# A change to a kernel

A Trainium2 kernel in Tile for eight cores. Each change is traced through the code before it is run; then its result is given, and at the end why.

## The inputs

From the reference program:

~~~python
D_MODEL = 1024
BATCH = 1
SEQ = 512
DEPTH = 2
GRID_W = 64
CTX_LEN = 256
N_MIXERS = 4
NORM_EPS = 1e-6
ROPE_THETA = 10000.0
HEAD_DIM = 64
BLOCK = 128
NEG_INF = -1e30
DIFF_HEADS = D_MODEL // (2 * HEAD_DIM)
DIFF_V_DIM = 2 * HEAD_DIM
DIFF_QK_WIDTH = 2 * DIFF_HEADS * HEAD_DIM
DIFF_V_WIDTH = DIFF_HEADS * DIFF_V_DIM
SHORT_CONV_W = 3
WIN_Q_HEADS = D_MODEL // HEAD_DIM
WIN_KV_HEADS = 4
WIN_GROUP = WIN_Q_HEADS // WIN_KV_HEADS
WINDOW = 128
SPAN = BLOCK + 2 * WINDOW
CONF_CONV_W = 31
D_FF = -(-(8 * D_MODEL) // (3 * 256)) * 256
kernel_name = "hybrid_interleaved_diffusion_block"
_drawn_inputs = setup_float32
def setup_float32(seed: int = 0) -> dict:
    key = jax.random.key(0)
    keys = iter(jax.random.split(key, 48))
    def nrm(shape, std):
        return jax.random.normal(next(keys), shape, jnp.float32) * std
    def gain(shape):
        return 1.0 + nrm(shape, 0.05)
    d = D_MODEL
    n_a, n_b, n_c, n_d = (_n_layers_of(k) for k in range(N_MIXERS))
    return {
        "x": nrm((BATCH, SEQ, d), 1.0),
        "c": nrm((BATCH, d), 1.0),
        "ctx": nrm((BATCH, CTX_LEN, d), 1.0),
        "c_ctx": nrm((d,), 1.0),
        "ada_w": nrm((DEPTH, d, 6 * d), 0.5 * d ** -0.5),
        "ada_b": nrm((DEPTH, 6 * d), 0.02),
        "norm1": gain((DEPTH, d)),
        "norm2": gain((DEPTH, d)),
        "ffn_w_gate_up": nrm((DEPTH, d, 2 * D_FF), d ** -0.5),
        "ffn_w_down": nrm((DEPTH, D_FF, d), D_FF ** -0.5),
        "diff_w_qkv": nrm((n_a, d, 2 * DIFF_QK_WIDTH + DIFF_V_WIDTH), d ** -0.5),
        "diff_w_o": nrm((n_a, DIFF_V_WIDTH, d), DIFF_V_WIDTH ** -0.5),
        "diff_q_norm": gain((n_a, HEAD_DIM)),
        "diff_k_norm": gain((n_a, HEAD_DIM)),
        "diff_lam_q1": nrm((n_a, HEAD_DIM), 0.1),
        "diff_lam_k1": nrm((n_a, HEAD_DIM), 0.1),
        "diff_lam_q2": nrm((n_a, HEAD_DIM), 0.1),
        "diff_lam_k2": nrm((n_a, HEAD_DIM), 0.1),
        "diff_subln": gain((n_a, DIFF_V_DIM)),
        "sc_w_in": nrm((n_b, d, 3 * d), d ** -0.5),
        "sc_conv_w": nrm((n_b, SHORT_CONV_W, d), SHORT_CONV_W ** -0.5),
        "sc_w_out": nrm((n_b, d, d), d ** -0.5),
        "win_w_qkv": nrm((n_c, d, (WIN_Q_HEADS + 2 * WIN_KV_HEADS) * HEAD_DIM), d ** -0.5),
        "win_w_o": nrm((n_c, d, d), d ** -0.5),
        "win_q_norm": gain((n_c, HEAD_DIM)),
        "win_k_norm": gain((n_c, HEAD_DIM)),
        "win_sink": nrm((n_c, WIN_Q_HEADS), 0.5),
        "cf_w_pw1": nrm((n_d, d, 2 * d), d ** -0.5),
        "cf_b_pw1": nrm((n_d, 2 * d), 0.01),
        "cf_dw_w": nrm((n_d, CONF_CONV_W, d), CONF_CONV_W ** -0.5),
        "cf_dw_b": nrm((n_d, d), 0.01),
        "cf_ln_g": gain((n_d, d)),
        "cf_ln_b": nrm((n_d, d), 0.01),
        "cf_w_pw2": nrm((n_d, d, d), d ** -0.5),
        "cf_b_pw2": nrm((n_d, d), 0.01),
    }
def setup_float32(seed=0):
    import zlib
    import numpy as np
    out = dict(_drawn_inputs(seed))
    spreads = {}
    factors = {'diff_q_norm': 8.0,
     'diff_k_norm': 8.0,
     'diff_lam_q1': 200.0,
     'diff_lam_k1': 3.383,
     'diff_lam_q2': 3.51,
     'diff_subln': 4.124,
     'norm2': 3.703}
    for name, (base, spread) in spreads.items():
        noise = np.random.default_rng([zlib.crc32(name.encode()), seed]).standard_normal(out[name].shape)
        drawn = base * np.exp(spread * noise) if base else spread * noise
        out[name] = jnp.asarray(drawn.astype(out[name].dtype))
    for name, factor in factors.items():
        out[name] = (out[name] * factor).astype(out[name].dtype)
    return out
def setup_inputs():
    return {k: jnp.asarray(v).astype(jnp.bfloat16) for k, v in setup_float32(0).items()}
~~~

## The kernel

This version passes the check below. Parts that the changes do not touch are left out, as marked.

~~~python
from contextlib import ExitStack
import math
import numpy as np
import ml_dtypes
import concourse.bass as bass
from concourse import mybir
BF = mybir.dt.bfloat16
F32 = mybir.dt.float32
HF = mybir.dt.float16
ACT = mybir.ActivationFunctionType
ALU = mybir.AluOpType
AX = mybir.AxisListType
ENG = mybir.EngineType
NOSYNC = mybir.DependencyInfo(mybir.DependencyClass.NoSync, mybir.DependencyReason.DATA)
SYNC = mybir.DependencyInfo(mybir.DependencyClass.Sync, mybir.DependencyReason.DATA)
P = 128
NC = 8
GROUPS = [list(range(NC))]
EPS = 1e-6
LAM_INIT = 0.2
TAB_LE = "natural_log_exp_and_others"
TAB_SILU = "silu_and_others"
def input_shard_spec():
    return {"ffn_w_down": (None, ("core_a", "core_b", "hbm"), None)}
def _const_tables():
    m = np.zeros((P, 4, P), np.float32)
    m[:, 0] = np.eye(P)
    for i in range(P):
        if ((i % 64) // 16) % 2 == 0:
            m[i + 16, 1, i] = -1.0
        else:
            m[i - 16, 1, i] = 1.0
    m[:64, 2, :64] = 1.0
    m[64:, 2, 64:] = 1.0
    m[:, 3] = 1.0
    inv = 10000.0 ** (-np.arange(16, dtype=np.float64) / 16)
    ang = np.zeros((P, 64))
    for p in range(P):
        ang[p] = np.arange(64) * inv[p % 16]
    cs = np.stack([np.cos(ang), np.sin(ang)], axis=1).astype(np.float32)
    return m.astype(ml_dtypes.bfloat16), cs
def kernel(tc, ins, outs):
    with tc.manual_schedule(engines={ENG.PE}):
        _body(tc, ins, outs)
def _body(tc, ins, outs):
    nc = tc.nc
    out = outs[0]
    cm_np, ct_np = _const_tables()
    cm_d = nc.inline_tensor(cm_np, name="constmats")
    ct_d = nc.inline_tensor(ct_np, name="ropetab")
    es = ExitStack()
    sb = es.enter_context(tc.sbuf_pool(name="sb", bufs=1))
    pg = es.enter_context(tc.psum_pool(name="pg", bufs=2))
    sp_cm = tc.sbuf_pool(name="sp", bufs=1)
    pools = [sp_cm.__enter__()]
    def T(shape, dt, name):
        return pools[0].tile(shape, dt, name=name, tag=name)
    def K(shape, dt, name):
        return sb.tile(shape, dt, name=name)
    def after(inst, prev, kind=NOSYNC):
        tc.add_manual_dep(inst.ins, prev.ins.name, kind, reason="order")
    gates = {}
    def gate(name, inst):
        for l in gates.get(name, ()):
            after(l, inst, SYNC)
    queue = []
    def ld(dst, src, win=None, lim=3):
        l = nc.sync.dma_start(out=dst, in_=src)
        if queue:
            after(l, queue[-1])
        if len(queue) >= lim:
            after(l, queue[-lim], SYNC)
        queue.append(l)
        if win:
            gates.setdefault(win, []).append(l)
        return l
# ... lines 77 to 117 stand in the diff
    for h in range(8):
        a_src = ins["ada_w"][bass.ds(pid // 4, 1), h * 128:(h + 1) * 128, bass.ds((pid % 4) * 1536, 1536)]
        ld(ada1[:, h:h + 1, :], a_src.rearrange("o k c -> (o k) c"))
    wo = K([P, 8, 1024], BF, "wo")
    for h in range(8):
        ld(wo[:, h:h + 1, :], kp(ins["diff_w_o"][0][h * P:(h + 1) * P, :]))
    wgu, wd = [], []
    def load_ffn(l, win=None):
        g = K([P, 8, 704], BF, f"wgu{l}")
        for j in range(4):
            for q in range(2):
                ld(g[:, 2 * j:2 * j + 2, q * 352:(q + 1) * 352],
                   kp(ins["ffn_w_gate_up"][l][256 * j:256 * j + 256, bass.ds(pid * 352 + q * 2816, 352)]), win)
        d = K([P, 3, 1024], BF, f"wd{l}")
        for j in range(3):
            w = 96 if j == 2 else 128
            ld(d[0:w, j, :], ins["ffn_w_down"][l][j * P:j * P + w, :], win)
        wgu.append(g)
        wd.append(d)
    load_ffn(0, "O")
    win = K([P, 8, 384], BF, "win")
    for j in range(3):
        for q in range(2):
            ld(win[:, 4 * q:4 * q + 4, j * 128:(j + 1) * 128], kp(ins["sc_w_in"][0][512 * q:512 * q + 512, bass.ds(pid * 128 + j * 1024, 128)]), "A")
    wout = K([P, 8, 1024], BF, "wout")
    for h in range(8):
        ld(wout[:, h:h + 1, :], kp(ins["sc_w_out"][0][h * P:(h + 1) * P, :]), "A")
    load_ffn(1, "B")
    ident, perm, bones, ones = (cm[:, j, :] for j in range(4))
    epst = K([P, 2], F32, "epst")
    nc.vector.memset(epst[:, 0:1], EPS)
    nc.vector.memset(epst[:, 1:2], -math.log(8.0))
    zz = K([P, 512], BF, "zz")
    nc.vector.memset(zz[:], 0.0)
    def warm(n, w=512):
        pw = pg.tile([P, 512], F32, name="pw", tag="bk")
        for _ in range(n):
            nc.tensor.matmul(pw[:, 0:w], lhsT=zz[:, 0:P], rhs=zz[:, 0:w], start=True, stop=True)
    def gather(dst, src, pat="R p f -> S p R f"):
        with tc.collective(replica_groups=GROUPS, shared_outs=[dst], sems=1) as cc:
            (s,) = cc.sems
            inc = cc.remote_dma_broadcast_einops(dst, src, remote_sem=s, repeat=pat)
            cc.wait_inc(s, inc, acquire=[dst])
            return cc.last_trigger
    def alltoall(dst, src):
        with tc.collective(replica_groups=GROUPS, shared_outs=[dst], sems=1) as cc:
            (s,) = cc.sems
            inc = cc.remote_dma_broadcast_einops(dst, src, remote_sem=s, rearrange="R p S f -> S p R f")
            cc.wait_inc(s, inc, acquire=[dst])
            return cc.last_trigger
# ... lines 168 to 182 stand in the diff
                                 start=(k == 0), stop=(k == 7))
# ... lines 184 to 336 stand in the diff
                st[i] = dict(sm=T([P, 8], F32, f"sm{i}"), dd=T([P, 2, P], BF, f"dd{i}"), e=[])
            sm = st[i]["sm"]
            S = pb.tile([P, 1024], F32, name="S", tag="S")
            for lo, hi in ((0, 512), (512, 768)):
                nc.tensor.matmul(S[:, lo:hi], lhsT=qT[64 * m:64 * m + 64, i * P:(i + 1) * P], rhs=kT[64 * m:64 * m + 64, lo:hi],
                                 start=True, stop=True)
            nc.vector.tensor_reduce(out=sm[:, m:m + 1], in_=S[:, 0:768], axis=AX.X, op=ALU.max, negate=True)
# ... lines 344 to 354 stand in the diff
                for m in range(2):
                    nc.tensor.matmul(pt[:, kt * P:(kt + 1) * P], lhsT=st[i]["e"][m][:, kt * P:(kt + 1) * P], rhs=st[i]["dd"][:, m, :],
                                     start=(m == 0), stop=(m == 1))
            at = T([P, 6, P], BF, f"at{i}")
            st[i]["at"] = at
            atf = at[:].rearrange("p k q -> p (k q)")
# ... lines 361 to 371 stand in the diff
            nc.tensor.matmul(pos[:, 0:256], lhsT=ones, rhs=osq[:, c], start=True, stop=True)
# ... lines 373 to 407 stand in the diff
        onorm(1)
        nc.vector.tensor_tensor(out=mod[:].rearrange("p a b c -> p (a b c)"), in0=mB[:].rearrange("p r j -> p (r j)"), in1=abT, op=ALU.add)
        for l in range(2):
            nc.vector.scalar_tensor_tensor(out=S2[:, l, :], in0=mod[:, l, 4, :], scalar=1.0, in1=n2T[:, 8 * l:8 * l + 8], op0=ALU.add, op1=ALU.mult)
        nc.vector.scalar_tensor_tensor(out=S1b[:], in0=mod[:, 1, 1, :], scalar=1.0, in1=n1T[:, 8:16], op0=ALU.add, op1=ALU.mult)
    sp_cm.__exit__(None, None, None)
    pools[0] = es.enter_context(tc.sbuf_pool(name="sl", bufs=1, reuse_waits="tile"))
    oall = K([P, 8, 64], BF, "oall")
    trig = alltoall(oall[:], oTn[:].rearrange("p (s t) -> p s t", s=8))
    gate("O", trig)
    pf = es.enter_context(tc.psum_pool(name="pf", bufs=6, reuse_waits="tile"))
    def fb(name, dt=F32, shape=None):
        return pf.tile(shape or [P, 512], dt, name=name, tag="bk")
    last_exp = [None]
    tables = []
    class Norm:
        def __init__(self, h, nm):
            self.h, self.nm, self.n = h, nm, 0
            self.sq = T([P, 8, 64], BF, "nsq")
            self.pss = pg.tile([P, 512], F32, name="nss", tag="bk")
        def square(self, f):
            nc.scalar.activation(self.sq[:, f:f + 2, :], self.h[:, f:f + 2, :], ACT.Square)
        def add(self, f):
            for k in (f, f + 1):
                nc.tensor.matmul(self.pss[:, 0:64], lhsT=ones, rhs=self.sq[:, k, :], start=(self.n == 0), stop=(self.n == 7))
                self.n += 1
        def send(self, S, sh):
            h = self.h
            r = T([P, 64], F32, "nr")
            ln = nc.scalar.activation(r[:], self.pss[:, 0:64], ACT.Ln, bias=epst[:, 0:1], scale=1.0 / 1024)
            if tables:
                after(ln, tables[-1])
            last_exp[0] = nc.scalar.activation(r[:], r[:], ACT.Exp, scale=-0.5)
            pieces = [(0, 2), (2, 4), (4, 8)]
            dst = [T([P, 8, hi - lo, 64], BF, f"nag{lo}") for lo, hi in pieces]
            ta = [T([P, hi - lo, 64], F32, f"nt{lo}") for lo, hi in pieces]
            aa = [T([P, hi - lo, 64], BF, f"na{lo}") for lo, hi in pieces]
            with tc.collective(replica_groups=GROUPS, shared_outs=[t[:] for t in dst], sems=len(pieces)) as cc:
                incs = []
                for q, (lo, hi) in enumerate(pieces):
                    nc.vector.tensor_tensor(out=ta[q][:], in0=h[:, lo:hi, :], in1=r[:].unsqueeze(1).broadcast_to([P, hi - lo, 64]), op=ALU.mult)
                    for f in range(lo, hi):
                        if q < 2 or f % 2:
                            nc.vector.tensor_scalar(out=aa[q][:, f - lo, :], in0=ta[q][:, f - lo, :], scalar1=S[:, f:f + 1],
                                                    scalar2=sh[:, f:f + 1], op0=ALU.mult, op1=ALU.add)
                        else:
                            last_exp[0] = nc.scalar.activation(aa[q][:, f - lo, :], ta[q][:, f - lo, :], ACT.Identity,
                                                               bias=sh[:, f:f + 1], scale=S[:, f:f + 1])
                    incs.append(cc.remote_dma_broadcast_einops(dst[q][:].rearrange("p r f t -> p r (f t)"),
                                                               aa[q][:].rearrange("p f t -> p (f t)"), remote_sem=cc.sems[q],
                                                               repeat="R p f -> S p R f"))
                self.trigger = cc.last_trigger
                for q in range(len(pieces)):
                    cc.wait_inc(cc.sems[q], incs[q], acquire=[dst[q][:].rearrange("p r f t -> p r (f t)")])
            return [(lo, hi, dst[q]) for q, (lo, hi) in enumerate(pieces)]
    def out_proj(w, act_in, hin, gate_, nm):
        hn = K([P, 8, 64], F32, "h" + nm)
        nrm = Norm(hn, nm)
        for f in range(0, 8, 2):
            py = fb("py" + nm, shape=[P, 2, 64])
            for q in range(2):
                for k in range(8):
                    nc.tensor.matmul(py[:, q, :], lhsT=w[:, k, (f + q) * P:(f + q + 1) * P], rhs=act_in[:, k, :], start=(k == 0), stop=(k == 7))
            for q in range(2):
                nc.vector.scalar_tensor_tensor(out=hn[:, f + q, :], in0=py[:, q, :], scalar=gate_[:, f + q:f + q + 1],
                                               in1=hin[:, f + q, :], op0=ALU.mult, op1=ALU.add)
            nrm.square(f)
            if f:
                nrm.add(f - 2)
        nrm.add(6)
        return hn, nrm
    COLS = [(0, 128), (128, 256), (256, 352)]
    def ffn(l, ag, finish):
        pgs = [fb(f"pgu{j}") for j in range(6)]
        act = []
        with tc.issue_after(last_exp[0].ins):
            pl = nc.scalar.preload_act_table_set(TAB_SILU)
        for lo, hi, t in ag:
            for j in (0, 3, 1, 4, 2, 5):
                c0, c1 = COLS[j % 3]
                o = 352 * (j // 3)
                for k in range(lo, hi):
                    nc.tensor.matmul(pgs[j][0:c1 - c0, :], lhsT=wgu[l][:, k, o + c0:o + c1], rhs=t[:, :, k - lo, :],
                                     start=(k == 0), stop=(k == 7))
        for j in range(3):
# ... lines 493 to 495 left out
            after(si, pl)
            a = T([P, 512], BF, f"act{j}")
            nc.vector.tensor_tensor(out=a[0:w], in0=sg[0:w], in1=pgs[3 + j][0:w], op=ALU.mult)
            act.append((a, w))
        g2 = mod[:, l, 5, :]
        if l == 0:
            with tc.issue_after(si.ins):
                tables.append(nc.scalar.preload_act_table_set(TAB_LE))
        pieces = [(0, 2), (2, 4), (4, 6), (6, 8)]
        snd = [T([P, 8, hi - lo, 64], BF, f"snd{lo}") for lo, hi in pieces]
        rcv = [T([P, 8, hi - lo, 64], BF, f"rcv{lo}") for lo, hi in pieces]
        def mm(pd, ft, j):
            a, w = act[j]
            nc.tensor.matmul(pd[:], lhsT=wd[l][0:w, j, ft * P:(ft + 1) * P], rhs=a[0:w], start=(j == 0), stop=(j == 2))
        def evac(pd, ft):
            q = ft // 2
            dst = snd[q][:, :, ft % 2, :]
            src = pd[:].rearrange("p (s t) -> p s t", s=8)
            if ft == 7:
                nc.scalar.activation(dst[:, 0:4, :], src[:, 0:4, :], ACT.Copy, scale=g2[:, ft:ft + 1])
                nc.vector.tensor_scalar(out=dst[:, 4:8, :], in0=src[:, 4:8, :], scalar1=g2[:, ft:ft + 1], scalar2=None, op0=ALU.mult)
            elif ft % 2 == 1:
                nc.scalar.activation(dst, src, ACT.Copy, scale=g2[:, ft:ft + 1])
            else:
                nc.vector.tensor_scalar(out=dst, in0=src, scalar1=g2[:, ft:ft + 1], scalar2=None, op0=ALU.mult)
        def summed(q):
            lo, hi = pieces[q]
            pr = fb("prs", shape=[P, hi - lo, 64])
            for r in range(8):
                nc.tensor.matmul(pr[:], lhsT=ident, rhs=rcv[q][:, r, :, :], start=(r == 0), stop=(r == 7))
            return pr
        with tc.collective(replica_groups=GROUPS, shared_outs=[t[:] for t in rcv], sems=len(pieces)) as cc:
            incs = []
            pds = [pg.tile([P, 512], F32, name="pd", tag="bk") for _ in range(2)]
            for ft in range(2):
                mm(pds[ft], ft, 0)
                mm(pds[ft], ft, 1)
            for ft in range(8):
                if ft < 2:
                    mm(pds[ft], ft, 2)
                    pd = pds[ft]
                else:
                    pd = fb("pd")
                    for j in range(3):
                        mm(pd, ft, j)
                evac(pd, ft)
                if ft % 2:
                    q = ft // 2
                    incs.append(cc.remote_dma_broadcast_einops(rcv[q][:].rearrange("p r f t -> p r (f t)"),
                                                               snd[q][:].rearrange("p s f t -> p s (f t)"), remote_sem=cc.sems[q],
                                                               rearrange="R p S f -> S p R f"))
# ... lines 547 to 550 left out
    h1, nrm = out_proj(wo, oall, h0, mod[:, 0, 2, :], "1")
    ag = nrm.send(S2[:, 0, :], mod[:, 0, 3, :])
    gate("A", nrm.trigger)
    warm(12)
    h2 = K([P, 8, 64], F32, "h2")
    nrm2 = []
    def fin0(q, piece, pr):
        lo, hi = piece
        if q == 0:
            nrm2.append(Norm(h2, "2"))
        nc.vector.tensor_tensor(out=h2[:, lo:hi, :], in0=pr[:], in1=h1[:, lo:hi, :], op=ALU.add)
        nrm2[0].square(lo)
        if q:
            nrm2[0].add(lo - 2)
        if q == 3:
            nrm2[0].add(lo)
    ffn(0, ag, fin0)
    ag = nrm2[0].send(S1b[:], mod[:, 1, 0, :])
    gate("B", nrm2[0].trigger)
    warm(10)
    pcv = [fb(f"pcv{j}") for j in range(3)]
    for lo, hi, t in ag:
        for j in (1, 2, 0):
            for k in range(lo, hi):
                nc.tensor.matmul(pcv[j][:], lhsT=win[:, k, j * P:(j + 1) * P], rhs=t[:, :, k - lo, :], start=(k == 0), stop=(k == 7))
    csb = T([P, 512], F32, "csb")
    nc.scalar.copy(csb[:], pcv[1][:])
# ... lines 578 to 580 left out
    nc.vector.tensor_tensor(out=cu[:, 1:513], in0=pcv[2][:], in1=csb[:], op=ALU.mult)
    bsb = T([P, 512], F32, "bsb")
    nc.scalar.copy(bsb[:], pcv[0][:])
    gg = T([P, 512], BF, "gg")
    for hf in range(2):
# ... lines 586 to 588 left out
        nc.vector.tensor_tensor(out=gg[:, 256 * hf:256 * hf + 256], in0=pcc[:, 0:256], in1=bsb[:, 256 * hf:256 * hf + 256], op=ALU.mult)
    gall = K([P, 8, 64], BF, "gall")
    alltoall(gall[:], gg[:].rearrange("p (s t) -> p s t", s=8))
    warm(5)
    h3, nrm = out_proj(wout, gall, h2, mod[:, 1, 2, :], "4")
    ag = nrm.send(S2[:, 1, :], mod[:, 1, 3, :])
    warm(12)
    hb = K([P, 8, 64], BF, "hb")
    oas = []
    def fin1(q, piece, pr):
        lo, hi = piece
        nc.vector.tensor_tensor(out=hb[:, lo:hi, :], in0=pr[:], in1=h3[:, lo:hi, :], op=ALU.add)
        pot = fb("pot", BF, [P, 1024])
        for k in range(lo, hi):
            nc.tensor.transpose(pot[0:64, (k - lo) * P:(k - lo + 1) * P], hb[:, k, :], ident)
# ... lines 604 to 606 left out
        oas.append((ob, oa))
    ffn(1, ag, fin1)
    with tc.collective(replica_groups=GROUPS, shared_outs=[oa[:] for _, oa in oas], sems=4) as cc:
        incs = []
        for q, (ob, oa) in enumerate(oas):
            incs.append(cc.remote_dma_broadcast_einops(oa[:], ob[:], remote_sem=cc.sems[q], repeat="R p f -> S p R f"))
        for q, (ob, oa) in enumerate(oas):
            cc.wait_inc(cc.sems[q], incs[q], acquire=[oa[:]])
    for q, (ob, oa) in enumerate(oas):
        nc.sync.dma_start(out=out[0, :, q * 256:(q + 1) * 256].rearrange("(r t) c -> t r c", r=8), in_=oa[:])
    es.close()
~~~

## The check

Each version is built for the chip and then run in the instruction-level simulator with its race detector on. The run must end, and the outputs must be finite and agree with the reference within bounds. A version can fail by a data race, a semaphore race, a deadlock, NaN or inf, wrong values, a read of memory that it has not written, or a refusal by the build. The simulator fills memory that was never written with NaN and refuses most reads of bytes that still belong to an earlier tile. Tile gives a tile its slot at its first write; tiles of one tag take their slots in the order in which the code first writes them, while other ready work may be reordered; a deadlock over slots is found when the kernel is built.

## Change 1, to the kernel above

~~~diff
--- before.py
+++ after.py
@@ -77,41 +77,39 @@
     def kp(src):
         return src.rearrange("(k p) c -> p k c", p=P)
     nc.scalar.preload_act_table_set(TAB_LE)
-    cc2 = T([P, 2, 8], BF, "cc2")
-    with nc.allow_non_contiguous_dma("conditioning vectors, features on partitions"):
-        nc.scalar.dma_start(out=cc2[:, 0, :], in_=ins["c"][0].rearrange("(k p) -> p k", p=P))
-        nc.scalar.dma_start(out=cc2[:, 1, :], in_=ins["c_ctx"][:].rearrange("(k p) -> p k", p=P))
     xa = T([P, 6, 1024], BF, "xa")
     cm = K([P, 4, P], BF, "cm")
     ada0 = T([P, 8, 256], BF, "ada0")
-    va = T([112, P], BF, "va")
+    va = T([P, P], BF, "va")
+    vb = T([24, P], BF, "vb")
     ct = T([P, 2, 64], F32, "ct")
+    wqkv = T([P, 8, 384], BF, "wqkv")
+    W = ins["diff_w_qkv"][0]
     xsrc = ins["x"][0].rearrange("(a p) c -> p a c", p=P)
-    ld(xa[:, 0:2, :], xsrc[:, 0:2, :], lim=99)
+    ld(xa[:, 0:1, :], xsrc[:, 0:1, :], lim=99)
+    nc.scalar.dma_start(out=va[112:120], in_=ins["c"][0].rearrange("(k p) -> k p", p=P))
+    nc.scalar.dma_start(out=va[120:128], in_=ins["c_ctx"][:].rearrange("(k p) -> k p", p=P))
+    nc.scalar.dma_start(out=cm[:], in_=cm_d[:])
+    nc.scalar.dma_start(out=va[0:16], in_=ins["norm1"].rearrange("l (k p) -> (l k) p", p=P))
+    nc.scalar.dma_start(out=va[16:112], in_=ins["ada_b"].rearrange("l (k p) -> (l k) p", p=P))
+    nc.scalar.dma_start(out=ct[:], in_=ct_d[:])
     pid = nc.sync.partition_id()
     ld(ada0[:], kp(ins["ada_w"][0][:, bass.ds(pid * 256, 256)]), lim=99)
+    ld(xa[:, 1:2, :], xsrc[:, 1:2, :], lim=99)
     ld(xa[:, 2:4, :], xsrc[:, 2:4, :], lim=99)
-    nc.gpsimd.dma_start(out=cm[:], in_=cm_d[:])
-    nc.gpsimd.dma_start(out=va[0:16], in_=ins["norm1"].rearrange("l (k p) -> (l k) p", p=P))
-    nc.gpsimd.dma_start(out=va[16:112], in_=ins["ada_b"].rearrange("l (k p) -> (l k) p", p=P))
-    nc.gpsimd.dma_start(out=ct[:], in_=ct_d[:])
-    wqkv = T([P, 8, 384], BF, "wqkv")
-    W = ins["diff_w_qkv"][0]
-    for j in range(2):
+    ld(vb[0:16], ins["norm2"].rearrange("l (k p) -> (l k) p", p=P), lim=99)
+    ld(vb[16:17], ins["diff_subln"][:], lim=99)
+    ld(vb[17:18].rearrange("o (a c) -> o a c", a=2), ins["diff_q_norm"][0:1, :].unsqueeze(1).broadcast_to([1, 2, 64]), lim=99)
+    ld(vb[18:19].rearrange("o (a c) -> o a c", a=2), ins["diff_k_norm"][0:1, :].unsqueeze(1).broadcast_to([1, 2, 64]), lim=99)
+    ld(vb[19:22], ins["sc_conv_w"][0][:, bass.ds(pid * P, P)], lim=99)
+    for j, n in enumerate(("diff_lam_q1", "diff_lam_q2", "diff_lam_k1", "diff_lam_k2")):
+        ld(vb[22 + j // 2:23 + j // 2, 64 * (j % 2):64 * (j % 2) + 64], ins[n][0:1, :], lim=99)
+    for j in (1, 0):
         for m in range(2):
             c0 = j * 128 + 64 * m
-            ld(wqkv[:, :, c0:c0 + 64], kp(W[:, bass.ds(pid * 64 + (j * 1024 + m * 512), 64)]), "mA", lim=99 if j == 0 else 3)
-    ld(xa[:, 4:6, :], ins["ctx"][0].rearrange("(a p) c -> p a c", p=P), "mA")
+            ld(wqkv[:, :, c0:c0 + 64], kp(W[:, bass.ds(pid * 64 + (j * 1024 + m * 512), 64)]), lim=99 if j else 3)
     ld(wqkv[:, :, 256:384], kp(W[:, bass.ds(pid * 128 + 2048, 128)]))
-    vb = T([22, P], BF, "vb")
-    lamv = T([P, 4, 64], BF, "lamv")
-    ld(vb[0:16], ins["norm2"].rearrange("l (k p) -> (l k) p", p=P), lim=8)
-    ld(vb[16:17], ins["diff_subln"][:], lim=8)
-    ld(vb[17:18].rearrange("o (a c) -> o a c", a=2), ins["diff_q_norm"][0:1, :].unsqueeze(1).broadcast_to([1, 2, 64]), lim=8)
-    ld(vb[18:19].rearrange("o (a c) -> o a c", a=2), ins["diff_k_norm"][0:1, :].unsqueeze(1).broadcast_to([1, 2, 64]), lim=8)
-    ld(vb[19:22], ins["sc_conv_w"][0][:, bass.ds(pid * P, P)], lim=8)
-    for j, n in enumerate(("diff_lam_q1", "diff_lam_k1", "diff_lam_q2", "diff_lam_k2")):
-        ld(lamv[:, j, :], ins[n][0:1, :].broadcast_to([P, 64]), lim=8)
+    ld(xa[:, 4:6, :], ins["ctx"][0].rearrange("(a p) c -> p a c", p=P))
     xo = T([64, 1024], BF, "xo")
     ld(xo[:], ins["x"][0, bass.ds(pid * 64, 64), :])
     ada1 = T([P, 8, 1536], BF, "ada1")
@@ -168,15 +166,20 @@
     with tc.psum_pool(name="pa", bufs=6) as pa:
         def bank(name, dt=F32, shape=None, pool=None):
             return (pool or pa).tile(shape or [P, 512], dt, name=name, tag="bk")
-        ccf = cc2[:].rearrange("p a k -> p (a k)")
+        warm(6)
+        pv = bank("pv", BF, [P, 1024], pg)
+        nc.tensor.transpose(pv[:, 0:128], va[:], ident)
+        vaT = K([P, P], F32, "vaT")
+        nc.vector.tensor_copy(vaT[:], pv[:, 0:128])
+        n1T, abT, ccf = vaT[:, 0:16], vaT[:, 16:112], vaT[:, 112:128]
         e16 = T([P, 16], F32, "e16")
-        nc.scalar.activation(e16[:], ccf, ACT.Exp, scale=-1.0)
+        nc.scalar.activation(e16[:], pv[:, 112:128], ACT.Exp, scale=-1.0)
         nc.vector.tensor_scalar(out=e16[:], in0=e16[:], scalar1=1.0, scalar2=None, op0=ALU.add)
         nc.vector.reciprocal(e16[:], e16[:])
         cT = T([P, 2, 8], HF, "cT")
         nc.vector.tensor_tensor(out=cT[:].rearrange("p a k -> p (a k)"), in0=ccf, in1=e16[:], op=ALU.mult)
-        warm(10)
-        pm = bank("pm")
+        warm(3)
+        pm = bank("pm", pool=pg)
         for j in range(2):
             for k in range(8):
                 nc.tensor.matmul(pm[:, 2 * j:2 * j + 2], lhsT=ada0[:, k, j * 128:(j + 1) * 128], rhs=cT[:, :, k],
@@ -184,153 +187,180 @@
         mA_s = T([P, 4], F32, "mA_s")
         nc.vector.tensor_copy(mA_s[:], pm[:, 0:4])
         mA = T([P, 8, 4], F32, "mA")
-        trig = gather(mA[:], mA_s[:])
-        gate("mA", trig)
-        pv = bank("pv", BF, [P, 1024])
-        nc.tensor.transpose(pv[:, 0:112], va[:], ident[0:112, 0:112])
-        vaT = K([P, 112], F32, "vaT")
-        nc.vector.tensor_copy(vaT[:], pv[:, 0:112])
-        n1T, abT = vaT[:, 0:16], vaT[:, 16:112]
-        warm(8)
+        gather(mA[:], mA_s[:])
         cs = T([P, 2, 8, 64], F32, "cs")
-        exps = []
         for p0 in (0, 32, 64, 96):
             sl = slice(p0, p0 + 32)
             if p0 % 64 == 0:
                 src = ct[sl, :, 0:8].unsqueeze(3).broadcast_to([32, 2, 8, 64])
             else:
                 src = ct[sl].unsqueeze(2).broadcast_to([32, 2, 8, 64])
-            exps.append(nc.gpsimd.tensor_copy(cs[sl], src))
-        after(exps[0], trig)
+            nc.gpsimd.tensor_copy(cs[sl], src)
         cos, sin = (cs[:, j].rearrange("p r c -> p (r c)") for j in range(2))
         xt = [xa[:, i, :] for i in range(6)]
         ss = T([P, 6], F32, "ss")
         rr = T([P, 6], F32, "rr")
         dg = T([P, 6, P], HF, "dg")
         junk = T([P, 2, 1024], BF, "junk")
-        for i in range(6):
-            if i % 2 == 0:
-                nc.scalar.activation(junk[:, 0, :], xt[i], ACT.Square, accum_out=ss[:, i:i + 1])
-            else:
-                nc.vector.scalar_tensor_tensor(out=junk[:, 1, :], in0=xt[i], scalar=1.0, in1=xt[i],
-                                               op0=ALU.mult, op1=ALU.mult, accum_out=ss[:, i:i + 1])
-            if i % 2:
-                lo, hi = i - 1, i + 1
-                nc.scalar.activation(rr[:, lo:hi], ss[:, lo:hi], ACT.Ln, bias=epst[:, 0:1], scale=1.0 / 1024)
-                nc.scalar.activation(rr[:, lo:hi], rr[:, lo:hi], ACT.Exp, scale=-0.5)
-                for q in range(lo, hi):
-                    nc.vector.tensor_scalar(out=dg[:, q, :], in0=ident, scalar1=rr[:, q:q + 1], scalar2=None, op0=ALU.mult)
-        mAv = mA[:].rearrange("p r (j c) -> p (r j) c", c=2)
-        sh1, S1 = [], []
-        for c in range(2):
-            s = T([P, 8], F32, f"sh1_{c}")
-            nc.vector.tensor_tensor(out=s[:], in0=mAv[:, 0:8, c], in1=abT[:, 0:8], op=ALU.add)
-            S = T([P, 8], F32, f"S1_{c}")
-            nc.vector.tensor_tensor(out=S[:], in0=mAv[:, 8:16, c], in1=abT[:, 8:16], op=ALU.add)
-            nc.vector.scalar_tensor_tensor(out=S[:], in0=S[:], scalar=1.0, in1=n1T[:, 0:8], op0=ALU.add, op1=ALU.mult)
-            sh1.append(s)
-            S1.append(S)
         aT = T([P, 8, 512], HF, "aT")
         acT = T([P, 8, 256], HF, "acT")
-        def flip(k, lo, hi, dst, c, px, o):
-            w = (hi - lo) * P
-            for i in range(lo, hi):
-                nc.tensor.matmul(px[:, o + (i - lo) * P:o + (i - lo + 1) * P], lhsT=xt[i][:, k * P:(k + 1) * P],
-                                 rhs=dg[:, i, :], start=True, stop=True)
-        def modulate(k, w, dst, c, px, o):
-            if k % 2 == 0:
-                nc.scalar.activation(dst[:, k, :], px[:, o:o + w], ACT.Identity, bias=sh1[c][:, k:k + 1], scale=S1[c][:, k:k + 1])
-            else:
-                nc.vector.tensor_scalar(out=dst[:, k, :], in0=px[:, o:o + w], scalar1=S1[c][:, k:k + 1],
-                                        scalar2=sh1[c][:, k:k + 1], op0=ALU.mult, op1=ALU.add)
+        def stats(lo):
+            for i in (lo, lo + 1):
+                if i % 2 == 0:
+                    nc.scalar.activation(junk[:, 0, :], xt[i], ACT.Square, accum_out=ss[:, i:i + 1])
+                else:
+                    nc.vector.scalar_tensor_tensor(out=junk[:, 1, :], in0=xt[i], scalar=1.0, in1=xt[i],
+                                                   op0=ALU.mult, op1=ALU.mult, accum_out=ss[:, i:i + 1])
+            hi = lo + 2
+            nc.scalar.activation(rr[:, lo:hi], ss[:, lo:hi], ACT.Ln, bias=epst[:, 0:1], scale=1.0 / 1024)
+            nc.scalar.activation(rr[:, lo:hi], rr[:, lo:hi], ACT.Exp, scale=-0.5)
+            for q in range(lo, hi):
+                nc.vector.tensor_scalar(out=dg[:, q, :], in0=ident, scalar1=rr[:, q:q + 1], scalar2=None, op0=ALU.mult)
+        def flip(lo):
+            for k in range(0, 8, 2):
+                px = bank("px")
+                for kk in range(2):
+                    for i in range(2):
+                        o = (2 * kk + i) * P
+                        nc.tensor.matmul(px[:, o:o + P], lhsT=xt[lo + i][:, (k + kk) * P:(k + kk + 1) * P],
+                                         rhs=dg[:, lo + i, :], start=True, stop=True)
+                dst = (acT[:, k:k + 2, :] if lo == 4 else aT[:, k:k + 2, lo * P:lo * P + 256])
+                src = px[:].rearrange("p (k t) -> p k t", k=2)
+                if k % 4 == 0:
+                    nc.scalar.copy(dst, src)
+                else:
+                    nc.vector.tensor_copy(dst, src)
+        stats(0)
+        warm(3)
+        flip(0)
+        stats(2)
+        pv2 = bank("pv2", BF, [P, 1024], pg)
+        nc.tensor.transpose(pv2[:, 0:24], vb[:], ident[0:24, 0:24])
+        vbT = K([P, 24], F32, "vbT")
+        nc.vector.tensor_copy(vbT[:], pv2[:, 0:24])
+        n2T = vbT[:, 0:16]
+        subT, qnT, knT, cwT = vbT[:, 16:17], vbT[:, 17:18], vbT[:, 18:19], vbT[:, 19:22]
+        warm(2)
+        flip(2)
+        mAv = mA[:].rearrange("p r (j c) -> p (r j) c", c=2)
+        sh1 = T([P, 8, 2], HF, "sh1")
+        S1 = T([P, 8, 2], F32, "S1")
+        nc.vector.tensor_tensor(out=S1[:], in0=mAv[:, 8:16, :], in1=abT[:, 8:16].unsqueeze(2).broadcast_to([P, 8, 2]), op=ALU.add)
+        nc.vector.scalar_tensor_tensor(out=S1[:], in0=S1[:], scalar=1.0, in1=n1T[:, 0:8].unsqueeze(2).broadcast_to([P, 8, 2]),
+                                       op0=ALU.add, op1=ALU.mult)
+        nc.vector.tensor_tensor(out=sh1[:], in0=mAv[:, 0:8, :], in1=abT[:, 0:8].unsqueeze(2).broadcast_to([P, 8, 2]), op=ALU.add)
+        Wl = T([P, 8, 384], HF, "Wl")
+        Wc = T([P, 8, 256], HF, "Wc")
+        def wscale(dst, src, s, c, hi):
+            for k in range(8):
+                nc.vector.tensor_scalar(out=dst[:, k, :], in0=src[:, k, :], scalar1=s[:, k, c:c + 1], scalar2=None, op0=ALU.mult)
+        for c0, c1 in ((128, 256), (0, 128), (256, 384)):
+            wscale(Wl[:, :, c0:c1], wqkv[:, :, c0:c1], S1, 0, 0)
+        stats(4)
+        wscale(Wc, wqkv[:, :, 128:384], S1, 1, 0)
+        pbi = bank("pbi", pool=pg)
         for k in range(8):
-            px = bank("px")
-            flip(k, 0, 4, aT, 0, px, 0)
-            modulate(k, 512, aT, 0, px, 0)
+            nc.tensor.matmul(pbi[:, 0:2], lhsT=wqkv[:, k, 128:256], rhs=sh1[:, k, :], start=(k == 0), stop=(k == 7))
+        for k in range(8):
+            nc.tensor.matmul(pbi[:, 2:3], lhsT=wqkv[:, k, 0:128], rhs=sh1[:, k, 0:1], start=(k == 0), stop=(k == 7))
         kT = T([P, 768], HF, "kT")
         qT = T([P, 512], HF, "qT")
-        def proj(col, src, w, nm):
+        bi = T([P, 4], F32, "bi")
+        nc.vector.tensor_copy(bi[:, 0:3], pbi[:, 0:3])
+        bk, bkc, bq = bi[:, 0:1], bi[:, 1:2], bi[:, 2:3]
+        nc.gpsimd.tensor_tensor(out=bi[:, 3:4], in0=bkc, in1=knT, op=ALU.mult)
+        gm = T([P, 2, 2, P], BF, "gm")
+        for j, g in enumerate((knT, qnT)):
+            nc.gpsimd.tensor_scalar(out=gm[:, j], in0=cm[:, 0:2, :], scalar1=g, scalar2=None, op0=ALU.mult)
+        def proj(w, src, n, nm):
             pq = bank("pq" + nm)
             for k in range(8):
-                nc.tensor.matmul(pq[:, 0:w], lhsT=wqkv[:, k, col:col + 128], rhs=src[:, k, :], start=(k == 0), stop=(k == 7))
+                nc.tensor.matmul(pq[:, 0:n], lhsT=w[:, k, :], rhs=src[:, k, :], start=(k == 0), stop=(k == 7))
             return pq
-        def head_norm1(pq, w, gain, nm, rope):
-            sq = T([P, w], BF, "sq" + nm)
-            nc.scalar.activation(sq[:], pq[:, 0:w], ACT.Square)
-            if not rope:
-                return sq, None, None
-            u = T([P, w], HF, "u" + nm)
-            v = T([P, w], HF, "v" + nm)
-            nc.vector.scalar_tensor_tensor(out=u[:], in0=pq[:, 0:w], scalar=gain, in1=cos, op0=ALU.mult, op1=ALU.mult)
-            nc.vector.scalar_tensor_tensor(out=v[:], in0=pq[:, 0:w], scalar=gain, in1=sin, op0=ALU.mult, op1=ALU.mult)
+        def head_norm1(pq, n, b, nm):
+            sq = T([P, n], BF, "sq" + nm)
+            nc.scalar.activation(sq[:], pq[:, 0:n], ACT.Square, bias=b)
+            if nm == "c":
+                u = T([P, n], F32, "u" + nm)
+                nc.scalar.activation(u[:], pq[:, 0:n], ACT.Identity, bias=bi[:, 3:4], scale=knT)
+                return sq, u
+            u = T([P, n], HF, "u" + nm)
+            v = T([P, n], HF, "v" + nm)
+            nc.vector.scalar_tensor_tensor(out=u[:], in0=pq[:, 0:n], scalar=b, in1=cos, op0=ALU.add, op1=ALU.mult)
+            nc.vector.scalar_tensor_tensor(out=v[:], in0=pq[:, 0:n], scalar=b, in1=sin, op0=ALU.add, op1=ALU.mult)
             return sq, u, v
-        def head_norm2(pq, w, gain, nm, dst, suv, bias):
-            sq, u, v = suv
+        def head_norm2(n, nm, dst, suv, bias, j=0):
             pss = bank("pss" + nm)
-            nc.tensor.matmul(pss[:, 0:w], lhsT=bones, rhs=sq[:], start=True, stop=True)
-            r = T([P, w], F32, "r" + nm)
-            nc.scalar.activation(r[:], pss[:, 0:w], ACT.Ln, bias=epst[:, 0:1], scale=1.0 / 64)
+            nc.tensor.matmul(pss[:, 0:n], lhsT=bones, rhs=suv[0][:], start=True, stop=True)
+            r = T([P, n], F32, "r" + nm)
+            nc.scalar.activation(r[:], pss[:, 0:n], ACT.Ln, bias=epst[:, 0:1], scale=1.0 / 64)
             nc.scalar.activation(r[:], r[:], ACT.Exp, scale=-0.5, bias=bias)
-            if u is None:
-                nc.vector.scalar_tensor_tensor(out=dst, in0=pq[:, 0:w], scalar=gain, in1=r[:], op0=ALU.mult, op1=ALU.mult)
+            if nm == "c":
+                nc.gpsimd.tensor_tensor(out=dst, in0=suv[1][:], in1=r[:], op=ALU.mult)
                 return
             pr = bank("pr" + nm)
-            nc.tensor.matmul(pr[:, 0:w], lhsT=ident, rhs=u[:], start=True, stop=False)
-            nc.tensor.matmul(pr[:, 0:w], lhsT=perm, rhs=v[:], start=False, stop=True)
-            nc.vector.tensor_tensor(out=dst, in0=pr[:, 0:w], in1=r[:], op=ALU.mult)
-        pv2 = bank("pv2", BF, [P, 1024], pg)
-        nc.tensor.transpose(pv2[:, 0:22], vb[:], ident[0:22, 0:22])
-        vbT = K([P, 22], F32, "vbT")
-        nc.vector.tensor_copy(vbT[:], pv2[:, 0:22])
-        n2T = vbT[:, 0:16]
-        subT, qnT, knT, cwT = vbT[:, 16:17], vbT[:, 17:18], vbT[:, 18:19], vbT[:, 19:22]
-        pqq = proj(0, aT, 512, "q")
-        hq = head_norm1(pqq, 512, qnT, "q", True)
-        pqk = proj(128, aT, 512, "k")
-        hk = head_norm1(pqk, 512, knT, "k", True)
-        for k in range(0, 8, 2):
-            px = bank("px")
-            for o in range(2):
-                flip(k + o, 4, 6, acT, 1, px, 256 * o)
-                modulate(k + o, 256, acT, 1, px, 256 * o)
-        head_norm2(pqq, 512, qnT, "q", qT[:], hq, epst[:, 1:2])
+            nc.tensor.matmul(pr[:, 0:n], lhsT=gm[:, j, 0, :], rhs=suv[1][:], start=True, stop=False)
+            nc.tensor.matmul(pr[:, 0:n], lhsT=gm[:, j, 1, :], rhs=suv[2][:], start=False, stop=True)
+            nc.vector.tensor_tensor(out=dst, in0=pr[:, 0:n], in1=r[:], op=ALU.mult)
+        pqk = proj(Wl[:, :, 128:256], aT, 512, "k")
+        hk = head_norm1(pqk, 512, bk, "k")
+        flip(4)
+        pqq = proj(Wl[:, :, 0:128], aT, 512, "q")
+        hq = head_norm1(pqq, 512, bq, "q")
+        pqc = proj(Wc[:, :, 0:128], acT, 256, "c")
+        hc = head_norm1(pqc, 256, bkc, "c")
+        pbv = bank("pbv", pool=pg)
+        for c in range(2):
+            for k in range(8):
+                nc.tensor.matmul(pbv[0:1, c * P:(c + 1) * P], lhsT=sh1[:, k, c:c + 1], rhs=wqkv[:, k, 256:384], start=(k == 0), stop=(k == 7))
+        brow = T([1, 2, P], HF, "brow")
+        nc.scalar.copy(brow[:].rearrange("o c f -> o (c f)"), pbv[0:1, 0:256])
+        head_norm2(512, "k", kT[:, 0:512], hk, 0.0, 0)
+        head_norm2(256, "c", kT[:, 512:768], hc, 0.0)
         vv = T([P, 6, P], BF, "vv")
-        def vproj(lo, hi, src, o):
+        def vproj(lo, hi, src, w, c, o):
             pvv = bank("pvv")
             for i in range(lo, hi):
+                d = pvv[:, (i - lo) * P:(i - lo + 1) * P]
                 for k in range(8):
-                    nc.tensor.matmul(pvv[:, (i - lo) * P:(i - lo + 1) * P], lhsT=src[:, k, (i - o) * P:(i - o + 1) * P],
-                                     rhs=wqkv[:, k, 256:384], start=(k == 0), stop=(k == 7))
+                    nc.tensor.matmul(d, lhsT=src[:, k, (i - o) * P:(i - o + 1) * P], rhs=w[:, k, :], start=(k == 0), stop=False)
+                nc.tensor.matmul(d, lhsT=cm[0:1, 3, :], rhs=brow[:, c, :], start=False, stop=True)
             nc.scalar.copy(vv[:, lo:hi, :].rearrange("p a c -> p (a c)"), pvv[:, 0:(hi - lo) * P])
-        vproj(0, 4, aT, 0)
-        head_norm2(pqk, 512, knT, "k", kT[:, 0:512], hk, 0.0)
-        pqc = proj(128, acT, 256, "c")
-        hc = head_norm1(pqc, 256, knT, "c", False)
-        vproj(4, 6, acT, 4)
-        head_norm2(pqc, 256, knT, "c", kT[:, 512:768], hc, 0.0)
+        vproj(0, 2, aT, Wl[:, :, 256:384], 0, 0)
+        head_norm2(512, "q", qT[:], hq, epst[:, 1:2], 1)
+        vproj(2, 4, aT, Wl[:, :, 256:384], 0, 0)
+        vproj(4, 6, acT, Wc[:, :, 128:256], 1, 4)
         lam = K([P, 8], F32, "lam")
-        lj = T([P, 64], F32, "lj")
+        lq = T([P, 2], F32, "lq")
+        onef = T([P, P], F32, "onef")
+        nc.gpsimd.memset(onef[:], 1.0)
+        nc.gpsimd.memset(lq[:], 0.0)
         for j in range(2):
-            nc.vector.scalar_tensor_tensor(out=lj[:], in0=lamv[:, 2 * j, :], scalar=1.0, in1=lamv[:, 2 * j + 1, :],
-                                           op0=ALU.mult, op1=ALU.mult, accum_out=lam[:, j:j + 1])
-        nc.scalar.activation(lam[:, 0:2], lam[:, 0:2], ACT.Exp)
+            sl = slice(64 * j, 64 * j + 64)
+            nc.gpsimd.tensor_tensor(out=lq[sl, j:j + 1], in0=vbT[sl, 22:23], in1=vbT[sl, 23:24], op=ALU.mult)
+        pl = bank("pl", pool=pg)
+        nc.tensor.matmul(pl[:, 0:2], lhsT=onef[:], rhs=lq[:], start=True, stop=True)
+        nc.scalar.activation(lam[:, 0:2], pl[:, 0:2], ACT.Exp)
         nlam, Li, nlL, epsL = lam[:, 2:3], lam[:, 4:5], lam[:, 5:6], lam[:, 6:7]
-        nc.vector.scalar_tensor_tensor(out=nlam, in0=lam[:, 1:2], scalar=-LAM_INIT, in1=lam[:, 0:1], op0=ALU.add, op1=ALU.subtract)
-        nc.vector.scalar_tensor_tensor(out=lam[:, 3:4], in0=nlam, scalar=-1.0, in1=nlam, op0=ALU.mult, op1=ALU.max)
-        nc.vector.tensor_scalar(out=lam[:, 3:4], in0=lam[:, 3:4], scalar1=1.0, scalar2=None, op0=ALU.max)
+        nc.gpsimd.scalar_tensor_tensor(out=nlam, in0=lam[:, 1:2], scalar=-LAM_INIT, in1=lam[:, 0:1], op0=ALU.add, op1=ALU.subtract)
+        nc.gpsimd.scalar_tensor_tensor(out=lam[:, 3:4], in0=nlam, scalar=-1.0, in1=nlam, op0=ALU.mult, op1=ALU.max)
+        nc.gpsimd.tensor_scalar(out=lam[:, 3:4], in0=lam[:, 3:4], scalar1=1.0, scalar2=None, op0=ALU.max)
         nc.vector.reciprocal(Li, lam[:, 3:4])
-        nc.vector.tensor_tensor(out=nlL, in0=nlam, in1=Li, op=ALU.mult)
-        nc.vector.scalar_tensor_tensor(out=epsL, in0=Li, scalar=EPS, in1=Li, op0=ALU.mult, op1=ALU.mult)
+        nc.gpsimd.tensor_tensor(out=nlL, in0=nlam, in1=Li, op=ALU.mult)
+        nc.gpsimd.scalar_tensor_tensor(out=epsL, in0=Li, scalar=EPS, in1=Li, op0=ALU.mult, op1=ALU.mult)
         g08 = K([P, 1], F32, "g08")
-        nc.vector.tensor_scalar(out=g08[:], in0=subT, scalar1=1.0 - LAM_INIT, scalar2=None, op0=ALU.mult)
+        nc.gpsimd.tensor_scalar(out=g08[:], in0=subT, scalar1=1.0 - LAM_INIT, scalar2=None, op0=ALU.mult)
     oTn = K([P, 512], BF, "oTn")
     mod = K([P, 2, 6, 8], F32, "mod")
     S2 = K([P, 2, 8], F32, "S2")
     S1b = K([P, 8], F32, "S1b")
     h0 = K([P, 8, 64], F32, "h0")
     dw = K([P, 3, P], BF, "dw")
+    mB_s = T([P, 12], F32, "mB_s")
+    mB = K([P, 8, 12], F32, "mB")
+    ro = T([P, 512], F32, "ro")
+    osq = T([P, 512], BF, "osq")
     with tc.psum_pool(name="pb", bufs=2, reuse_waits="tile") as pb, tc.psum_pool(name="pb1", bufs=1, reuse_waits="tile") as pb1:
-        po = pg.tile([P, 512], F32, name="po", tag="bk")
         st = {}
         def scores(i, m):
             if m == 0:
@@ -344,11 +374,12 @@
             e = T([P, 768], BF, f"e{i}_{m}")
             nc.scalar.activation(e[:], S[:, 0:768], ACT.Exp, bias=sm[:, m:m + 1], scale=1.0, accum_out=sm[:, 2 + m:3 + m])
             st[i]["e"].append(e)
-            if m == 1:
-                nc.vector.reciprocal(sm[:, 4:6], sm[:, 2:4])
-                for mm in range(2):
-                    nc.gpsimd.tensor_scalar(out=st[i]["dd"][:, mm, :], in0=ident, scalar1=sm[:, 4 + mm:5 + mm],
-                                            scalar2=(Li if mm == 0 else nlL), op0=ALU.mult, op1=ALU.mult)
+        def weights(i):
+            sm = st[i]["sm"]
+            nc.vector.reciprocal(sm[:, 4:6], sm[:, 2:4])
+            for mm in range(2):
+                nc.vector.tensor_scalar(out=st[i]["dd"][:, mm, :], in0=ident, scalar1=sm[:, 4 + mm:5 + mm],
+                                        scalar2=(Li if mm == 0 else nlL), op0=ALU.mult, op1=ALU.mult)
         def combine(i):
             pt = pb1.tile([P, 1024], F32, name="pt", tag="pt")
             for kt in range(6):
@@ -361,11 +392,13 @@
             nc.scalar.copy(atf[:, 0:512], pt[:, 0:512])
             nc.vector.tensor_copy(atf[:, 512:768], pt[:, 512:768])
         def values(i):
+            if i == 0:
+                st["po"] = pg.tile([P, 512], F32, name="po", tag="bk")
+            po = st["po"]
             for kt in range(6):
                 nc.tensor.matmul(po[:, i * P:(i + 1) * P], lhsT=vv[:, kt, :], rhs=st[i]["at"][:, kt, :], start=(kt == 0), stop=(kt == 5))
-        ro = T([P, 512], F32, "ro")
-        osq = T([P, 512], BF, "osq")
         def onorm(hf):
+            po = st["po"]
             c = slice(256 * hf, 256 * hf + 256)
             nc.scalar.activation(osq[:, c], po[:, c], ACT.Square)
             pos = pg.tile([P, 512], F32, name="pos", tag="bk")
@@ -373,35 +406,43 @@
             nc.scalar.activation(ro[:, c], pos[:, 0:256], ACT.Ln, bias=epsL, scale=1.0 / 128)
             nc.scalar.activation(ro[:, c], ro[:, c], ACT.Exp, scale=-0.5)
             nc.vector.scalar_tensor_tensor(out=oTn[:, c], in0=po[:, c], scalar=g08[:, 0:1], in1=ro[:, c], op0=ALU.mult, op1=ALU.mult)
+        def modpart(c):
+            if c == 0:
+                st["pm2"] = pg.tile([P, 512], F32, name="pm2", tag="bk")
+            for j in range(3 * c, 3 * c + 3):
+                for k in range(8):
+                    nc.tensor.matmul(st["pm2"][:, j:j + 1], lhsT=ada1[:, k, j * 128:(j + 1) * 128], rhs=cT[:, 0, k:k + 1],
+                                     start=(k == 0), stop=(k == 7))
         scores(0, 0)
         scores(0, 1)
-        scores(1, 0)
-        combine(0)
-        scores(1, 1)
         pxo = pg.tile([P, 1024], BF, name="pxo", tag="bk")
         for k in range(8):
             nc.tensor.transpose(pxo[:, k * 64:(k + 1) * 64], xo[:, k * P:(k + 1) * P], ident[0:64, 0:64])
-        nc.vector.tensor_copy(h0[:].rearrange("p k t -> p (k t)"), pxo[:, 0:512])
+        nc.scalar.copy(h0[:].rearrange("p k t -> p (k t)"), pxo[:, 0:512])
+        scores(1, 0)
+        weights(0)
+        scores(1, 1)
+        combine(0)
         scores(2, 0)
+        weights(1)
         values(0)
+        scores(2, 1)
+        modpart(0)
         combine(1)
-        scores(2, 1)
-        pm2 = pg.tile([P, 512], F32, name="pm2", tag="bk")
-        for j in range(12):
-            for k in range(8):
-                nc.tensor.matmul(pm2[:, j:j + 1], lhsT=ada1[:, k, j * 128:(j + 1) * 128], rhs=cT[:, 0, k:k + 1],
-                                 start=(k == 0), stop=(k == 7))
-        mB_s = T([P, 12], F32, "mB_s")
-        nc.vector.tensor_copy(mB_s[:], pm2[:, 0:12])
-        mB = K([P, 8, 12], F32, "mB")
-        gather(mB[:], mB_s[:])
+        scores(3, 0)
+        weights(2)
+        modpart(1)
         values(1)
-        scores(3, 0)
+        scores(3, 1)
+        modpart(2)
         combine(2)
-        scores(3, 1)
-        onorm(0)
+        weights(3)
+        modpart(3)
         values(2)
         combine(3)
+        nc.vector.tensor_copy(mB_s[:], st["pm2"][:, 0:12])
+        gather(mB[:], mB_s[:])
+        onorm(0)
         for j in range(3):
             nc.gpsimd.tensor_scalar(out=dw[:, j, :], in0=ident, scalar1=cwT[:, j:j + 1], scalar2=1.0, op0=ALU.mult, op1=ALU.mult)
         values(3)
~~~

### Trace

1. Hunks in order.
- Loads: `cc2` and `lamv` go. `va` grows to 128 rows and `vb` to 24. Constants move from the gpsimd to the scalar queue, and `wqkv` order becomes j=1,0.
- Conditioning: `pv` and `pm` move to `pg`. `ccf` becomes `vaT[:, 112:128]`.
- Gather: the gate "mA" and `after(exps[0], trig)` go.
- Modulation: it is folded into new weights `Wl`, `Wc`, with biases `pbi`, `pbv`, `brow`. Gains fold into `gm`, and `pa` keeps 6 banks.
- Lambda: a float32 matmul into `pl`, with the small arithmetic on gpsimd.
- Attention: `weights`, `modpart`, lazy `po`, and a new PE order over `pg`'s two banks.

2. Are all `va` and `vb` rows written before the transposes? For `va`: 0:16 norm1, 16:112 ada_b (2·48 rows), 112:120 c, 120:128 c_ctx, so 128 in all. For `vb`: 0:16, 16, 17, 18, 19:22, then j=0 fills row 22 columns 0:64, j=1 row 22 columns 64:128, j=2 and 3 row 23 likewise. All 24 rows are full. `ident[0:24, 0:24]` fits.

3. `ccf` columns are c for k=0..7, then c_ctx, matching `cT` "p a k". `e16` reads bf16 from `pv` on ScalarE while VectorE copies the same bank. Tile orders two engines on one bank, and the Trainium skill allows PSUM reads of any dtype.

4. Removed waits: "mA" gated only input loads after the trigger, and `exps[0]` only ordered a table copy. Neither protected bytes. `cs` still waits for `ct`, and readers of `mA` wait through `acquire=[dst]`. No load now carries "mA", so no gate entry is left dangling. `lim=99` merely drops throttling.

5. Folding algebra. Old: q = W·(S·xn + sh). New: (W·S)·xn + W·sh. `S1[:, k, c]` takes `mAv[:, 8:16, :]`, where chunk 2r+j of core r is a 128-feature block, as before. `pbi[:, 0:2]` gives k biases for c=0,1, and `pbi[:, 2:3]` the q bias for c=0. `bk`, `bkc`, `bq` pick 0, 1, 2. Each group runs start at k=0 and stop at 7, one after the other, so a second start's clearing of the bank's bits harms no open group.

6. Gains: `gm[:, j, 1]` scales row p of `perm` by gain p, which equals scaling v before the permutation. Gains are bf16 inputs, so bf16 `gm` holds them exactly. j=0 is `knT` and the k call passes 0; the q call passes 1. Context: scale·pq + bkc·knT is right. Its last product runs on gpsimd with SBUF `u`, `r`, `kT`, so no PSUM operand reaches that engine.

7. Values: `brow` [1,256] comes from `pbv[0:1]`. The closing matmul uses `cm[0:1, 3, :]`, a row of ones, with start=False, stop=True. For i=0,1 each 128-column group closes before the next opens. The bf16-by-fp16 pairing already occurs in `ada0` times `cT`.

8. `flip`: k=0 puts kk=0, i=0,1 at columns 0,128 and kk=1 at 256,384; the copy views [P,2,256] into `aT[:, k:k+2, lo*P:lo*P+256]`. lo=2 fills 256:512 and lo=4 goes to `acT`. Shapes agree to k=6.

9. `pa` order: four px, four px, pqk, four px, pqq, pqc, pssk, prk, pssc, pvv, pssq, prq, pvv, pvv. Each px is freed by its copy; `pqk` is freed by square, u and v, none of which needs later PE work. No cycle over six slots.

10. `pg` in attention: `pxo` is freed by the h0 copy; `po` and `pm2` then hold both slots. `pos` in `onorm(0)` needs one. `pm2` is complete at `modpart(3)`, and the `mB_s` copy frees it before `onorm(0)`, without needing `values(3)`. Does `values(3)` write `po` while ScalarE reads it? It is the same bank, so Tile orders them. The second `pos` reuses the freed slot.

11. `weights(i)` follows `scores(i,1)` and precedes `combine(i)` for i=0,1,2,3. `modpart(0..3)` covers columns 0..11, exactly the twelve copied.

12. Lambda: `lq` is zeroed, then [0:64,0] = q1·k1 and [64:128,1] = q2·k2; the all-ones float32 matmul sums the columns onto every partition. gpsimd `scalar_tensor_tensor` has only SBUF operands. The Trainium skill does not say which engines issue it.

13. Space, in bytes per partition. Long-lived tiles first touched before `sp` closes: cm 1024, wo 16384, wgu 22528, wd 12288, win 6144, wout 16384, zz 1024, vaT 512, oTn 1024, h0 2048, dw 768, others about 1056; total about 81184. `sp`: xa, ada0, va, vb, ct, wqkv 23552; xo, ada1 26624; cs 4096; dg 1536; junk 4096; aT, acT 12288; Wl, Wc 10240; kT, qT, gm 3584; squares 2560; u, v 5120; r 5120; vv, brow, onef 2560; ro, osq 3072; dd, e, at 20480; small about 672; total about 125600. Sum 206784.

14. The Trainium skill gives about 208 KiB, 212992 bytes, so 206784 fits. Tiles of `sb` first requested after `sp` exits (oall, h1, h2, h4, gall, hb: 9216) would raise it to 216000 if reserved from the start, 3008 over. The printed lines do not settle that reservation. Space stays the open risk.

15. No wrong index, missing write, slot cycle or unsafe bank access was found. The riskiest access is `pos` taking `pm2`'s slot, closed by `nc.vector.tensor_copy(mB_s[:], st["pm2"][:, 0:12])` ahead of `onorm(0)`. The version is expected to pass. A build refusal for space, or for the gpsimd operand form, is the next likeliest.

Verdict before the run: it passes the check (chance of passing: 60 in 100).

### Result

The version was refused by the build.

~~~text
ValueError: I-589: Engine Pool is invalid for TensorScalarPtr instruction. Must be DVE. A scalar_tensor_tensor runs only on the Vector engine (DVE), and the compiler refuses the program. Use nc.vector.scalar_tensor_tensor
~~~

## Trying a fix

Step 12 of the trace left open which engine may issue this form, and step 15 named "the gpsimd operand form" as a possible refusal. The message settles it: Pool cannot run `scalar_tensor_tensor`. Three lambda lines use it there: `nlam`, `lam[:, 3:4]` and `epsL`. All three need `nc.vector`.

~~~diff
--- before.py
+++ after.py
@@ -343,10 +343,10 @@
         nc.scalar.activation(lam[:, 0:2], pl[:, 0:2], ACT.Exp)
         nlam, Li, nlL, epsL = lam[:, 2:3], lam[:, 4:5], lam[:, 5:6], lam[:, 6:7]
-        nc.gpsimd.scalar_tensor_tensor(out=nlam, in0=lam[:, 1:2], scalar=-LAM_INIT, in1=lam[:, 0:1], op0=ALU.add, op1=ALU.subtract)
-        nc.gpsimd.scalar_tensor_tensor(out=lam[:, 3:4], in0=nlam, scalar=-1.0, in1=nlam, op0=ALU.mult, op1=ALU.max)
+        nc.vector.scalar_tensor_tensor(out=nlam, in0=lam[:, 1:2], scalar=-LAM_INIT, in1=lam[:, 0:1], op0=ALU.add, op1=ALU.subtract)
+        nc.vector.scalar_tensor_tensor(out=lam[:, 3:4], in0=nlam, scalar=-1.0, in1=nlam, op0=ALU.mult, op1=ALU.max)
         nc.gpsimd.tensor_scalar(out=lam[:, 3:4], in0=lam[:, 3:4], scalar1=1.0, scalar2=None, op0=ALU.max)
         nc.vector.reciprocal(Li, lam[:, 3:4])
         nc.gpsimd.tensor_tensor(out=nlL, in0=nlam, in1=Li, op=ALU.mult)
-        nc.gpsimd.scalar_tensor_tensor(out=epsL, in0=Li, scalar=EPS, in1=Li, op0=ALU.mult, op1=ALU.mult)
+        nc.vector.scalar_tensor_tensor(out=epsL, in0=Li, scalar=EPS, in1=Li, op0=ALU.mult, op1=ALU.mult)
         g08 = K([P, 1], F32, "g08")
         nc.gpsimd.tensor_scalar(out=g08[:], in0=subT, scalar1=1.0 - LAM_INIT, scalar2=None, op0=ALU.mult)
~~~

No printed `scalar_tensor_tensor` is left on gpsimd. The arithmetic and tiles stay as they were, and Tile orders the crossings between Pool and Vector on `lam`. Two faults may have been hidden: the space total, 216000 bytes against about 208 KiB if the late `sb` tiles are reserved from the start, and the Pool `memset` of `lq` followed by a write that starts at partition 64. Passing is somewhat more likely than not. Chance of passing: 60 in 100.

The patched version was refused by the build.

~~~text
ValueError: Not enough space for pool "sp" with 122.65625 kb per partition, max_allocated=0 in MemoryType.SB. There was 119.5625 kb per partition left
Pool allocated at kernel.py:55
~~~

### A second try, on top of the first

The first fault is gone: the engine refusal no longer appears, and the space shortage it hid now shows. Pool `sp` needs 122.65625 KiB, or 125600 bytes, the sum in step 13. Only 119.5625 KiB, or 122432 bytes, is left, so the late `sb` tiles of step 14 do count from the start. The excess is 3168 bytes. The change set it off by adding `Wl` and `Wc` (10240 bytes), `onef`, `brow`, `gm` and a float32 `uc`. A repair must free at least 3168 bytes. The folded weights should stay. The eight `e{i}_{m}` tiles each have their own slot of 1536 bytes, yet `combine(0)` precedes `scores(2, 0)` and `combine(1)` precedes `scores(3, 0)`. Two query blocks' slots therefore suffice; sharing only one `m` would free 3072 bytes, too few.

~~~diff
--- before.py
+++ after.py
@@ -372,5 +372,5 @@
                                  start=True, stop=True)
             nc.vector.tensor_reduce(out=sm[:, m:m + 1], in_=S[:, 0:768], axis=AX.X, op=ALU.max, negate=True)
-            e = T([P, 768], BF, f"e{i}_{m}")
+            e = T([P, 768], BF, f"e{i % 2}_{m}")
             nc.scalar.activation(e[:], S[:, 0:768], ACT.Exp, bias=sm[:, m:m + 1], scale=1.0, accum_out=sm[:, 2 + m:3 + m])
             st[i]["e"].append(e)
~~~

Four slots of 1536 bytes go, so `sp` falls by 6144 to 119456 bytes, 2976 under what is left. The exponentials of blocks 2 and 3 now wait for the matmuls of `combine(0)` and `combine(1)`, which stand earlier in TensorE's fixed order and need nothing later, so no cycle arises. What remains is a race or a value fault that no build has yet reached, such as the `lq` writes on Pool. Chance of passing: 73 in 100.

The patched version passed the check.

The run confirms both patches together: three lambda lines on `nc.vector` and shared `e` slots pass the check, though the patched version was not run on a chip. The patch cures both faults for the check. It gives up three of the moves to GpSimd. Sharing `at{i}` likewise would free 3072 bytes, 96 too few alone.

## Why change 1 failed

Two faults stood in this version, one behind the other.

The first is a rule on engine and opcode, which the first message states: a `scalar_tensor_tensor` runs only on VectorE. Shapes, memories and order do not enter. Before the change the three lambda lines were `nc.vector.scalar_tensor_tensor`, and that engine choice protected them. The moved `nc.gpsimd.tensor_scalar` and `nc.gpsimd.tensor_tensor` lines stay in the version that passes, so the build accepts those.

The second is a rule on space, shown by the next build: the tiles of `sp` must fit in what `sb` leaves of a partition, and the late tiles of `sb` take their room although `sp` closes before they are first written. With one slot per name, every new name adds its full size. Before the change the folded weights `Wl` and `Wc` and the smaller new tiles did not exist. Slots are saved by giving one tag to tiles whose uses do not overlap in the code's order, as `f"e{i % 2}_{m}"` does.

On a chip. The build refuses this version, so no program exists and nothing reaches a chip.

The trace in hindsight. Step 12 looked at the memory of the `scalar_tensor_tensor` operands and left engine legality open. The expectation in step 15 is what failed: it forecast a pass, with space and the gpsimd operand form only as runners-up. Both runners-up came true.

The printed code gave a warning sign for the first. Every `scalar_tensor_tensor` shown before the change was on `nc.vector`, while `nc.gpsimd` already issued `tensor_scalar` and `tensor_copy`. The three moved lines were therefore a new pairing of engine and opcode to doubt, as was `nc.gpsimd.tensor_tensor`, which the build accepts. That sign falls short of proof; the rule itself comes from the message.

For the second, step 13's sum for `sp` was exact, and step 14 named the reservation and came within 160 bytes of the shortage. It left the question open, and the second build settled it. A total that exceeds the limit under one plausible reading deserved more weight than a 60 in 100 chance of passing gave it.

To carry over. When a change moves an instruction from `nc.vector` to `nc.gpsimd`, check that Pool accepts that very opcode as well as the operands' memory; `scalar_tensor_tensor` runs only on VectorE. When it adds tiles, count a long-lived pool's later tiles from the start too.
